# A change to a kernel

A Trainium2 kernel in Tile. Each change is traced through the code before it is run; then its result is given, and at the end why.

## The inputs

From the reference program:

~~~python
D_MODEL = 1024
BATCH = 1
SEQ = 256
DEPTH = 2
N_A_LAYERS = (DEPTH + 1) // 2
N_C_LAYERS = DEPTH // 2
D_FF = 4 * D_MODEL
EPS = 1e-6
NEG = -1e30
CONV_WIDTH = D_MODEL // 2
CONV_GROUPS = 8
CONV_K = 3
MLA_HEADS = 8
MLA_NOPE = 64
MLA_ROPE = 32
MLA_V = 64
MLA_KV_RANK = 256
MLA_Q_RANK = 3 * MLA_KV_RANK
ROPE_THETA = 10000.0
MLA_Q_BLOCK = 128
A_IN = 3 * CONV_WIDTH + MLA_Q_RANK + MLA_KV_RANK + MLA_ROPE
A_MIX = CONV_WIDTH + MLA_HEADS * MLA_V
NSA_HEADS = 16
NSA_GROUPS = 4
NSA_REP = NSA_HEADS // NSA_GROUPS
NSA_DH = 64
CMP_LEN = 32
CMP_STRIDE = 16
SLC_LEN = 64
N_SEL = 16
WINDOW = 512
NSA_Q_BLOCK = 32
FORCE_BONUS = 1e4
KV_W = NSA_GROUPS * NSA_DH
C_MIX = NSA_HEADS * NSA_DH
C_IN = C_MIX + 6 * KV_W + 3 * NSA_HEADS
kernel_name = "hybrid_shortconv_mla_nsa_trunk"
_drawn_inputs = setup_inputs
def setup_inputs(seed: int = 0) -> dict:
    key = jax.random.key(seed)
    ks = jax.random.split(key, 24)
    nA, nC, D = N_A_LAYERS, N_C_LAYERS, D_MODEL
    gain = lambda k, shape: 1.0 + _normal(k, shape, 0.05)
    return {
        "x": _normal(ks[0], (BATCH, SEQ, D), 1.0),
        "norm_mix_pre": gain(ks[1], (DEPTH, D)),
        "norm_mix_post": gain(ks[2], (DEPTH, D)),
        "norm_mlp_pre": gain(ks[3], (DEPTH, D)),
        "norm_mlp_post": gain(ks[4], (DEPTH, D)),
        "mlp_w1": _normal(ks[5], (DEPTH, D, D_FF), D ** -0.5),
        "mlp_w2": _normal(ks[6], (DEPTH, D_FF, D), D_FF ** -0.5),
        "a_w_in": _normal(ks[7], (nA, D, A_IN), D ** -0.5),
        "a_conv_w": _normal(ks[8], (nA, CONV_K, CONV_WIDTH), CONV_K ** -0.5),
        "a_q_norm": gain(ks[9], (nA, MLA_Q_RANK)),
        "a_w_q_up": _normal(ks[10], (nA, MLA_Q_RANK, MLA_HEADS * (MLA_NOPE + MLA_ROPE)), MLA_Q_RANK ** -0.5),
        "a_kv_norm": gain(ks[11], (nA, MLA_KV_RANK)),
        "a_w_kv_up": _normal(ks[12], (nA, MLA_KV_RANK, MLA_HEADS * (MLA_NOPE + MLA_V)), MLA_KV_RANK ** -0.5),
        "a_w_out": _normal(ks[13], (nA, A_MIX, D), A_MIX ** -0.5),
        "c_w_in": _normal(ks[14], (nC, D, C_IN), D ** -0.5),
        "c_cmp_pe_k": _normal(ks[15], (nC, CMP_LEN, NSA_DH), 0.1),
        "c_cmp_w1_k": _normal(ks[16], (nC, CMP_LEN, NSA_DH, NSA_DH), (CMP_LEN * NSA_DH) ** -0.5),
        "c_cmp_w2_k": _normal(ks[17], (nC, NSA_DH, NSA_DH), NSA_DH ** -0.5),
        "c_cmp_pe_v": _normal(ks[18], (nC, CMP_LEN, NSA_DH), 0.1),
        "c_cmp_w1_v": _normal(ks[19], (nC, CMP_LEN, NSA_DH, NSA_DH), (CMP_LEN * NSA_DH) ** -0.5),
        "c_cmp_w2_v": _normal(ks[20], (nC, NSA_DH, NSA_DH), NSA_DH ** -0.5),
        "c_w_out": _normal(ks[21], (nC, C_MIX, D), C_MIX ** -0.5),
    }
def setup_inputs(seed=0):
    import zlib
    import numpy as np
    out = dict(_drawn_inputs(seed))
    spreads = {}
    factors = {'a_q_norm': 7.798, 'a_kv_norm': 4.996, 'c_cmp_pe_k': 8.0}
    for name, (base, spread) in spreads.items():
        noise = np.random.default_rng([zlib.crc32(name.encode()), seed]).standard_normal(out[name].shape)
        drawn = base * np.exp(spread * noise) if base else spread * noise
        out[name] = __import__('jax').numpy.asarray(drawn.astype(out[name].dtype))
    for name, factor in factors.items():
        out[name] = (out[name] * factor).astype(out[name].dtype)
    return out
~~~

## The kernel

This version passes the check below. Parts that the changes do not touch are left out, as marked.

~~~python
import heapq
from contextlib import ExitStack
import numpy as np
import concourse.bass as bass
import concourse.tile as tile
from concourse import mybir
from concourse._compat import with_exitstack
F32 = mybir.dt.float32
F32R = mybir.dt.float32r
AF = mybir.ActivationFunctionType
OP = mybir.AluOpType
AX = mybir.AxisListType
PSUM = bass.MemoryType.PSUM
P = 128
S = 256
D = 1024
EPS = 1e-6
NEG = -1e30
BIG = 3e38
A_HEADS = 8
C_HEADS = 16
GRP = 4
REP = 4
DH = 64
# ... lines 25 to 30 stand in the diff
        self.cp = ctx.enter_context(tc.tile_pool(name="consts", bufs=1))
        self.mp = ctx.enter_context(tc.tile_pool(name="main", bufs=1))
        self.wp = ctx.enter_context(tc.tile_pool(name="weights", bufs=1))
        self.pa = ctx.enter_context(tc.tile_pool(name="acc", bufs=2, space=PSUM))
        self.pt = ctx.enter_context(tc.tile_pool(name="trp", bufs=2, space=PSUM))
        self.pool_no = 0
        self.tmp = []
        self.clk, self.pend, self.seq, self.busy = 0.0, [], 0, False
    def tick(self, ns):
        self.clk += ns
        if self.busy:
            return
        while self.pend and self.pend[0][0] <= self.clk:
            self.pop()
    def pop(self):
        _, _, fn = heapq.heappop(self.pend)
        was, self.busy = self.busy, True
        fn()
        self.busy = was
    def defer(self, ns, fn):
        heapq.heappush(self.pend, (self.clk + ns, self.seq, fn))
        self.seq += 1
    def rxof(self, rx, t):
        self.need(lambda: rx[t] is not None)
        return rx[t]
    def need(self, ready):
        while not ready():
            self.pop()
    def flush(self):
        while self.pend:
            self.pop()
    def mm(self, ps, a, b, start, stop, passes=1):
        self.nc.tensor.matmul(ps, a, b, start=start, stop=stop)
        n = 1
        for d in b.shape[1:]:
            n *= d
        self.tick(passes * max(25.0, n / 2.4 + 2.5))
    def tr(self, dst, src):
        self.nc.tensor.transpose(dst, src, self.ident)
        self.tick(109.0)
    def tr_r(self, dst, src):
        self.nc.tensor.transpose(dst.bitcast(F32R), src, self.ident_r)
        self.tick(56.0)
    def mm3(self, ps, x, w, start, stop):
        (xh, xl), (wh, wl) = x, w
        self.mm(ps, xh, wh, start, False)
        self.mm(ps, xh, wl, False, False)
        self.mm(ps, xl, wh, False, stop)
    def pool(self, name, **kw):
        self.pool_no += 1
        return self.tc.tile_pool(name=f"{name}{self.pool_no}", bufs=1, reuse_waits="tile", **kw)
    def small(self, w, tag, bufs=4):
        return self.mp.tile([P, w], F32, name=tag, tag=tag, bufs=bufs)
    def scratch(self, tag):
        return self.mp.tile([P, 512], F32, name=tag, tag=tag, bufs={"sq": 1, "pst": 2}[tag])
    def trp(self):
        return self.pt.tile([P, 4, P], F32, name="tr", tag="tr", bufs=2)
# ... lines 88 to 102 left out
    def chunk(self, ap, k, n, pool_hi=False, extra=False):
        nc = self.nc
        raw = self.wp.tile([P, 1024], F32, name="raw", tag="raw", bufs=4)[:, :k * n]
        nc.sync.dma_start(raw, ap)
        pool, tag, bufs = (self.xp, "x", XB) if extra else (self.wp, "w", WB)
        hi = pool.tile([P, 1024], F32R, name=tag + "hi", tag=tag + "hi", bufs=bufs)[:, :k * n]
        lo = pool.tile([P, 1024], F32R, name=tag + "lo", tag=tag + "lo", bufs=bufs)[:, :k * n]
        m = k * n // 2
        for i in range(2):
            sl = slice(i * m, (i + 1) * m)
            if pool_hi:
                nc.gpsimd.tensor_scalar(hi[:, sl], raw[:, sl], 1.0, 1.0, OP.mult, OP.mult)
            else:
                nc.scalar.activation(hi[:, sl], raw[:, sl], AF.Copy)
            nc.vector.tensor_tensor(lo[:, sl], raw[:, sl], hi[:, sl].bitcast(F32), op=OP.subtract)
        return hi.rearrange("p (k n) -> p k n", k=k), lo.rearrange("p (k n) -> p k n", k=k)
    def acc(self, i):
        return self.pa.tile([P, 512], F32, name=f"acc{i % 2}", tag=f"acc{i % 2}", bufs=2)
# ... lines 121 to 124 left out
    def kstep(self, ps, x, t, kt, w, i, first, last):
        self.mm3(ps, self.xslice(x, t, kt), (w[0][:, i, :], w[1][:, i, :]), first, last)
    def chunks(self, wname, j, cs, k, n, pool_hi=False, extra=0):
        return [self.chunk(self.A[wname][j, c], k, n, pool_hi, i < extra) for i, c in enumerate(cs)]
    def group(self, x, wname, j, nkt, n, epi, side, k=2, order=(0, 1), cs=None, major="t"):
        for _ in self.group_steps(x, wname, j, nkt, n, epi, side, k, order, cs, major):
            pass
    def group_steps(self, x, wname, j, nkt, n, epi, side, k=2, order=(0, 1), cs=None, major="t"):
        if cs is None:
            cs = self.chunks(wname, j, range(nkt // k), k, n)
        ps = {}
        if major == "t":
            seq = [(t, kt) for t in order for kt in range(nkt)]
        else:
            seq = [(t, c * k + i) for c in range(nkt // k) for t in order for i in range(k)]
        for t, kt in seq:
            if t not in ps:
                ps[t] = self.acc(side)[:, :n]
            self.kstep(ps[t], x, t, kt, cs[kt // k], kt % k, kt == 0, kt == nkt - 1)
            if kt == nkt - 1:
                epi(t, ps[t])
            yield
# ... lines 147 to 153 left out
        for hi, lo, src, gcol in parts:
            nc.scalar.activation(hi, src, AF.Copy, scale=gcol)
        for hi, lo, src, gcol in parts:
            nc.vector.scalar_tensor_tensor(lo, src, gcol, hi.bitcast(F32), OP.mult, OP.subtract)
    def transposed(self, src, gcols, res, q, new=None, n=4):
        new = new or self.xt_tile
        h, l = new("h"), new("l")
        ps = self.trp()
# ... lines 162 to 165 left out
    def xnorm(self, t):
        ms = self.small(2, "ms")
        for i in range(2):
            self.nc.scalar.activation(self.scratch("sq"), self.X[t][:, i * 512:(i + 1) * 512], AF.Square,
                                      scale=1.0 / 32.0, accum_out=ms[:, i:i + 1])
        return self.rstd_of((ms[:, 0:1], ms[:, 1:2]), EPS, "rx")
    def finish(self, t, ps, ms, cg, gp, idx, x, rx):
        nc = self.nc
        with self.tc.high_priority():
            sl = slice(cg * 512, (cg + 1) * 512)
# ... lines 176 to 182 left out
            for i in range(2):
                sl = slice(i * 512, (i + 1) * 512)
# ... lines 185 to 196 left out
    def gain_post(self, i):
        g = self.mp.tile([P, D], F32, name="gpost", tag="gpost", bufs=1)
        self.nc.sync.dma_start(g, self.A["gpost"][i:i + 1, :].to_broadcast([P, D]))
        return g
    def two_sided(self, x, wname, nkt, fin, k=2, tail=4, head=None, ahead=None):
        W = self.A[wname]
        ps = [[None, None], [None, None]]
        begun = set()
        if head is not None:
            ps[0], done = head
            begun |= {(0, 0), (0, 1)}
        else:
            done = 0
        def steps(c, cg, t, w):
            if ps[cg][t] is None:
                ps[cg][t] = self.acc(cg)
            for i in range(k):
                kt = c * k + i
                self.kstep(ps[cg][t], x, t, kt, w, i, (cg, t) not in begun, kt == nkt - 1)
                begun.add((cg, t))
        body = (nkt - tail) // k
        for c in range(body):
            for cg in range(2):
                if cg == 0 and c < done:
                    continue
                w = self.chunk(W[cg, c], k, 512)
                for t in range(2):
                    steps(c, cg, t, w)
        cs = [(c, cg, self.chunk(W[cg, c], k, 512)) for cg in range(2) for c in range(body, nkt // k)]
        if ahead is not None:
            ahead()
        for t in range(2):
            ms = self.small(2, "ms")
            for c, cg, w in cs:
                steps(c, cg, t, w)
                if c == nkt // k - 1:
                    fin(t, ps[cg][t], ms, cg)
    def w1_ahead(self, layer):
        self.open_extra()
        self.ahead = self.chunks(f"w1_{layer}", 0, range(4), 2, 512, extra=XB)
    def mlp(self, layer, x, rx, fin):
        nc, A = self.nc, self.A
# ... lines 239 to 267 left out
    def mixer_a(self, x, rx, fin):
        nc, A = self.nc, self.A
        with ExitStack() as st:
# ... lines 271 to 285 left out
            with self.pool("lc") as cpool:
# ... lines 287 to 321 left out
                qT = lp.tile([96, A_HEADS, S], F32, name="qT")
                kT = lp.tile([96, A_HEADS, S], F32, name="kT")
                ready = {}
                def heads_t(src, dst, j, t, name):
                    def fn():
                        pt = self.trp()
# ... lines 328 to 336 left out
                def epi_q(j):
                    def epi(t, ps):
                        q4 = qs[t][:, 4 * j:4 * j + 4, :]
                        p4 = ps.rearrange("p (h d) -> p h d", h=4)
                        qr = lp.tile([P, 128], F32, name="qr", tag="qr", bufs=2).rearrange("p (h d) -> p h d", h=4)
                        nc.scalar.activation(qr, p4[:, :, 64:96], AF.Copy, scale=rq[t])
                        nc.scalar.activation(q4[:, :, 0:64], p4[:, :, 0:64], AF.Copy, scale=rq[t])
                        self.rope(q4[:, :, 64:96], qr, rope_t[:, t], 4)
                        self.defer(3500.0, heads_t(qs, qT, j, t, "q"))
                    return epi
                def epi_k(t, ps):
                    nc.scalar.activation(ks[t][:, :, 0:64], ps.rearrange("p (h d) -> p h d", h=8), AF.Copy,
                                         scale=rkv[t])
                def epi_v(t, ps):
                    nc.vector.tensor_scalar(vs[t], ps.rearrange("p (h d) -> p h d", h=8), rkv[t], None, OP.mult)
                self.open_extra()
                cs = self.start(x)
# ... lines 354 to 367 left out
            mixT = [[None, None], [None, None]]
            mla = [[ap.tile([P, 4, P], F32R, name=f"ml{c}{t}") for c in "hl"] for t in range(2)]
            yps = [None]
            def head_qk(h):
                pr = []
                sc = pp.tile([P, 512], F32, name="sc", tag="sc", bufs=1)
                sps = [sc[:, 0:128], sc[:, 128:384]]
                for t in range(2):
                    self.need(lambda: ("q", h // 4, t) in ready and ("k", h // 4, t) in ready)
                    self.mm(sps[t], qT[:, h, t * P:(t + 1) * P], kT[:, h, :(t + 1) * P], True, True, 4)
                for t in range(2):
                    nk = (t + 1) * P
                    nm, sm, rs = self.small(1, "nm"), self.small(1, "sm"), self.small(1, "rs")
                    pb = ap.tile([P, nk], F32, name=f"pb{t}", tag=f"pb{t}", bufs=2)
                    nc.vector.tensor_tensor_reduce(pb, sps[t], mask[:, 256 - nk:], -1.0, BIG, OP.add, OP.min, nm)
                    nc.scalar.activation(pb, pb, AF.Exp, bias=nm, scale=-1.0, accum_out=sm)
                    nc.vector.reciprocal(rs, sm)
                    nc.gpsimd.tensor_scalar(pb, pb, rs, 1.0, OP.mult, OP.mult)
                    pr.append(pb)
                self.defer(3400.0, lambda: head_t(h, pr))
# ... lines 388 to 395 left out
            def head_pv(h, psb):
                if h % 2 == 0:
                    yps[0] = pp.tile([P, 512], F32, name="yp", tag="yp", bufs=1)[:, :256]
# ... lines 399 to 413 left out
            def epi_hv(t, ps):
                u = ap.tile([P, 512], F32, name="cu", tag="cu", bufs=2)
                nc.vector.scalar_tensor_tensor(u, ps, self.rxof(rx, t), gcs[t], OP.mult, OP.mult)
                def later():
                    pt = self.trp()
# ... lines 419 to 423 left out
            def epi_gb(t, ps):
# ... lines 425 to 433 left out
                def later():
                    pt = self.trp()
# ... lines 436 to 441 left out
                    nc.vector.tensor_tensor(ml, cv, mh.bitcast(F32), op=OP.subtract)
                    mixT[t][1] = (mh, ml)
                self.defer(1500.0, later)
            self.group(x, "a_in", 3, 8, 512, epi_gb, 1)
            gp = self.gain_post(0)
            self.two_sided(mixT, "a_out", 8, lambda *a: fin(*a, gp), ahead=lambda: self.w1_ahead(0))
    def rope(self, dst, src, tab, h):
# ... lines 449 to 452 left out
        x1, x2 = src[:, :, 0:16], src[:, :, 16:32]
        nc.gpsimd.tensor_tensor(a[:, :, 0:16], x2, sin, op=OP.mult)
        nc.gpsimd.tensor_tensor(a[:, :, 16:32], x1, sin, op=OP.mult)
        nc.vector.tensor_tensor(dst[:, :, 0:16], x1, cos, op=OP.mult)
        nc.vector.tensor_tensor(dst[:, :, 16:32], x2, cos, op=OP.mult)
        nc.vector.tensor_tensor(dst[:, :, 0:16], dst[:, :, 0:16], a[:, :, 0:16], op=OP.subtract)
        nc.vector.tensor_tensor(dst[:, :, 16:32], dst[:, :, 16:32], a[:, :, 16:32], op=OP.add)
    def compress_blocks(self, pool, pp, z, tok, t):
        nc = self.nc
        pt = self.trp()
        for g in range(GRP):
            self.tr(pt[:, g, :], tok[:, g, :])
        nc.scalar.activation(z[0:64, 0:4, t * P:(t + 1) * P], pt[0:64], AF.Copy)
        lo = max(t * P - 1, 0)
        nc.vector.tensor_copy(z[64:128, 0:4, lo:(t + 1) * P - 1], pt[64:128, :, 1 - t:])
    def compress(self, pool, pp, z, w1, name, hout):
        nc = self.nc
        ph = pp.tile([P, 512], F32, name="sc", tag="sc", bufs=2)
        for i in range(16):
            self.mm(ph[0:64, 0:75], w1[:, i, :], z[:, :, 2 * i:2 * i + 225:16], i == 0, i == 15, 4)
        b = pool.tile([64, 1], F32, name=name + "b")
        nc.vector.tensor_copy(b, ph[0:64, 60:61])
        xx = pool.tile([64, 60], F32, name=name + "x")
        nc.vector.tensor_scalar(xx, ph[0:64, 0:60], b, None, OP.add)
        y = pool.tile([64, 60], F32, name=name + "y")
        nc.vector.tensor_tensor(y, xx, xx, op=OP.mult)
        nc.vector.tensor_scalar(y, y, 0.044715, 1.0, OP.mult, OP.add)
        nc.vector.tensor_tensor(y, y, xx, op=OP.mult)
        nc.scalar.activation(y, y, AF.Exp, scale=-2.0 * 0.7978845608028654)
        nc.vector.tensor_scalar(y, y, 1.0, None, OP.add)
        nc.vector.reciprocal(y, y)
        hout(xx.rearrange("p (g n) -> p g n", g=GRP), y.rearrange("p (g n) -> p g n", g=GRP))
    def mixer_c(self, x, rx, fin):
        nc, A = self.nc, self.A
        with ExitStack() as st:
            lp = st.enter_context(self.pool("ca"))
            pp = st.enter_context(self.pool("caps", space=PSUM))
            cbias = lp.tile([P, 2, C_HEADS, 16], F32, name="cbias")
# ... lines 491 to 503 stand in the diff
            rq = [None, None]
            q1cs = []
            def rq_of(t):
                if rq[t] is None:
                    rq[t] = self.mp.tile([P, 1], F32, name=f"rq8{t}")
                    nc.vector.tensor_scalar(rq[t], self.rxof(rx, t), 0.125, None, OP.mult)
                return rq[t]
            with self.pool("cmp") as kp:
                tok = [kp.tile([P, 8, P], F32, name=f"tok{t}") for t in range(2)]
                w1 = [kp.tile([P, 16, 64], F32, name="cw1_" + n) for n in "kv"]
                z = [kp.tile([P, 5, S], F32, name="z_" + n) for n in "kv"]
                w2k = kp.tile([64, P], F32, name="w2k")
                w2v = kp.tile([64, 64], F32, name="w2v")
                hk = kp.tile([64, GRP, NCMP], F32, name="hk")
                hv = kp.tile([64, GRP, 3, 16], F32, name="hv")
                nc.gpsimd.memset(hv, 0.0)
                left = [0]
                def epi_c(t, ps):
                    src = ps.rearrange("p (b d) -> p b d", b=8)[:, :, None, :].to_broadcast([P, 8, 2, 64])
                    nc.scalar.activation(tok[t].rearrange("p b (c d) -> p b c d", c=2), src, AF.Copy, scale=self.rxof(rx, t))
                    for i in range(2):
                        def fn(i=i):
                            self.compress_blocks(kp, pp, z[i], tok[t][:, 4 * i:4 * i + 4, :], t)
# ... lines 527 to 529 left out
                def fold(i):
                    if i == 0:
                        self.compress(kp, pp, z[0], w1[0], "ck", out_k)
                        self.defer(3500.0, last_k)
                    else:
                        self.compress(kp, pp, z[1], w1[1], "cv", out_v)
                        self.defer(3500.0, last_v)
                def out_k(xx, y):
                    nc.vector.tensor_tensor(hk, xx, y, op=OP.mult)
                def out_v(xx, y):
                    for c in range(3):
                        nc.vector.tensor_tensor(hv[:, :, c, 0:NCMP], xx, y, op=OP.mult)
                def last_k():
                    ph = pp.tile([P, 512], F32, name="sc", tag="sc", bufs=2)
                    self.mm(ph[:, 0:60], w2k, hk.rearrange("p g n -> p (g n)"), True, True, 4)
                    pk = ph[:, 0:60].rearrange("p (g n) -> p g n", g=GRP)
                    nc.scalar.activation(kc[:, :, 0, 0:NCMP], pk, AF.Copy)
                    nc.vector.tensor_tensor(kc[:, :, 1, 0:NCMP], pk, kc[:, :, 0, 0:NCMP].bitcast(F32),
                                            op=OP.subtract)
                    left[0] += 1
                def last_v():
                    ph = pp.tile([P, 512], F32, name="sc", tag="sc", bufs=2)
# ... lines 552 to 562 stand in the diff
                    h = kp.tile([P, 8, 2, 64], F32R, name="kdh", tag="kdh", bufs=1)
                    l = kp.tile([P, 8, 2, 64], F32R, name="kdl", tag="kdl", bufs=1)
                    nc.scalar.activation(h, p8[:, :, None, :].to_broadcast([P, 8, 2, 64]), AF.Copy, scale=self.rxof(rx, t))
                    for c in range(2):
                        nc.vector.scalar_tensor_tensor(l[:, :, c, :], p8, self.rxof(rx, t), h[:, :, c, :].bitcast(F32),
                                                       OP.mult, OP.subtract)
                    def later(src, dst, br):
                        pt = self.trp()
                        for g in range(GRP):
                            self.tr_r(pt[:, g, :], src[:, br * 4 + g].rearrange("p c d -> p (c d)"))
                        if br == 0:
                            nc.scalar.activation(dst[:, :, br, t, :], pt, AF.Copy)
                        else:
                            nc.vector.tensor_copy(dst[:, :, br, t, :], pt)
                        left[0] += 1
                    for i, (src, dst) in enumerate(((h, kTh), (l, kTl))):
                        for br in range(2):
                            self.defer(2200.0 + 1200.0 * i + 600.0 * br,
# ... lines 581 to 593 stand in the diff
                def epi_g(t, ps):
                    e = kp.tile([P, 48], F32, name="ge", tag="ge", bufs=1)
                    nc.scalar.activation(e, ps, AF.Copy, scale=self.rxof(rx, t))
                    nc.scalar.activation(e, e, AF.Exp, scale=-1.0)
                    nc.vector.tensor_scalar(e, e, 1.0, None, OP.add)
                    g2 = gates[t].rearrange("p a b -> p (a b)")
                    nc.vector.reciprocal(g2, e)
                    nc.vector.tensor_scalar(g2[:, 0:16], g2[:, 0:16], has[:, t:t + 1], None, OP.mult)
                cs = self.ahead
                for i, n in enumerate("kv"):
                    nc.sync.dma_start(w1[i], A["cw1_" + n])
                    nc.sync.dma_start(z[i][:, 4, :], A["pe_" + n])
                nc.sync.dma_start(w2k, A["w2k"])
                nc.sync.dma_start(w2v, A["w2v"])
                nc.sync.dma_start(has, A["has"])
                nc.sync.dma_start(cbias, A["cbias"])
                self.group(x, "c_in", 0, 8, 512, epi_c, 0, cs=cs)
# ... lines 611 to 617 stand in the diff
            def epi_q(j):
                def epi(t, ps):
                    q8 = qp.tile([P, 8, P], F32R, name="q8", tag="q8", bufs=1)
                    p8 = ps.rearrange("p (h d) -> p h d", h=8)
                    r = rq_of(t)
                    nc.scalar.activation(q8[:, :, 0:64], p8, AF.Copy, scale=r)
                    nc.vector.scalar_tensor_tensor(q8[:, :, 64:128], p8, r, q8[:, :, 0:64].bitcast(F32),
                                                   OP.mult, OP.subtract)
                    def later(i):
                        pt = self.trp()
                        for r in range(4):
                            self.tr_r(pt[:, r, :], q8[:, 4 * i + r, :])
                        nc.scalar.activation(qT[t][2 * j + i], pt, AF.Copy)
                        got.add((2 * j + i, t))
                    for i in range(2):
# ... lines 633 to 678 stand in the diff
                                                   OP.add, OP.min, nm[:, br:br + 1])
# ... lines 680 to 694 stand in the diff
                for b in range(n):
                    self.tr(pt[:, b, :], pb[:, b * P:(b + 1) * P])
                nc.scalar.activation(ph[:, :, r, :], pt[:, 0:n, :], AF.Copy)
                nc.vector.tensor_tensor(pl[:, :, r, :], pt[:, 0:n, :], ph[:, :, r, :].bitcast(F32), op=OP.subtract)
            def unit_pv(gp, g, t):
                par, nb = g % 2, t + 1
                ph, pl = pts[g, t]
# ... lines 702 to 723 stand in the diff
                        nc.scalar.activation(m2, y, AF.Copy)
# ... lines 725 to 767 stand in the diff
        for h in range(8):
            g, r = 2 * gp + h // 4, h % 4
            self.mm(sp[:, h * 32:(h + 1) * 32], qT[g][:, r, :], kc[:, g].rearrange("p c n -> p (c n)"), True, True, 4)
        s3 = qp.tile([P, 8, 16], F32, name="cs3", tag="cs3", bufs=2)
        nc.vector.tensor_reduce(s3, sp[:, 0:256].rearrange("p (h c n) -> p h n c", h=8, c=2), AX.X, OP.add)
        nc.vector.tensor_tensor(s3, s3, cbias[:, 8 * gp:8 * gp + 8, :], op=OP.add)
        m = self.small(8, "cmx")
        nc.vector.tensor_reduce(m, s3, AX.X, OP.max)
        nc.vector.tensor_tensor(s3, s3, m[:, :, None].to_broadcast([P, 8, 16]), op=OP.subtract)
        nc.scalar.activation(s3, s3, AF.Exp)
        z = self.small(8, "csm")
        nc.vector.tensor_reduce(z, s3, AX.X, OP.add)
        nc.vector.reciprocal(z, z)
        nc.vector.tensor_tensor(z, z, gates[:, 0, 8 * gp:8 * gp + 8], op=OP.mult)
        nc.vector.tensor_tensor(s3, s3, z[:, :, None].to_broadcast([P, 8, 16]), op=OP.mult)
        pc = qp.tile([P, 8, 3, 16], F32R, name="cpc", tag="cpc", bufs=2)
        nc.scalar.activation(pc[:, :, 0:3:2, :], s3[:, :, None, :].to_broadcast([P, 8, 2, 16]), AF.Copy)
        nc.vector.tensor_tensor(pc[:, :, 1, :], s3, pc[:, :, 0, :].bitcast(F32), op=OP.subtract)
        def later(i):
            pt = self.trp()
            for r in range(4):
                self.tr_r(pt[0:48, r, :], pc[:, 4 * i + r].rearrange("p c n -> p (c n)"))
            o = qp.tile([48, 512], F32R, name="ptc", tag="ptc", bufs=4)
            nc.scalar.activation(o.rearrange("p (a b) -> p a b", a=4), pt[0:48], AF.Copy)
            ptc[2 * gp + i, t] = o
        return [lambda i=i: later(i) for i in range(2)]
    def start(self, x):
        nc, A = self.nc, self.A
        W = A["a_in"]
        cs = []
        with self.pool("init") as ip:
            raws = [ip.tile([P, 8, P], F32, name=f"x0{t}") for t in range(2)]
            def part(t, q):
                nc.sync.dma_start(raws[t][:, 4 * q:4 * q + 4, :], A["xT"][t, :, 4 * q:4 * q + 4, :])
                h, l = self.xt_tile("h"), self.xt_tile("l")
                self.split_scaled_([(h[:, i, :], l[:, i, :], raws[t][:, 4 * q + i, :],
                                    self.cols[:, 4 * q + i:4 * q + i + 1]) for i in range(4)])
                x[t][q] = (h, l)
            part(0, 0)
            cs.append(self.chunk(W[0, 0], 2, 512, pool_hi=True))
            part(1, 0)
            cs.append(self.chunk(W[0, 1], 2, 512, pool_hi=True))
            part(0, 1)
            part(1, 1)
            cs.append(self.chunk(W[0, 2], 2, 512, extra=True))
            cs.append(self.chunk(W[0, 3], 2, 512))
        for t in range(2):
            nc.sync.dma_start(self.X[t], A["x"][t * P:(t + 1) * P, :])
            self.rx0[t] = self.xnorm(t)
        nc.sync.dma_start(self.ident, A["ident"])
        nc.scalar.activation(self.ident_r, self.ident, AF.Copy)
        return cs
    def run(self):
        nc, A = self.nc, self.A
# ... lines 822 to 826 left out
        nc.scalar.activation(self.small(1, "warm"), self.mhalf, AF.Exp)
        nc.sync.dma_start(self.cols, A["cols"])
        self.X = [self.mp.tile([P, D], F32, name=f"X{t}") for t in range(2)]
        x, rx = [[None, None], [None, None]], [None, None]
        self.rx0 = rx
        with self.tc.manual_schedule(engines={mybir.EngineType.PE}):
            for layer in range(2):
                for part in range(2):
                    idx = 2 * layer + part + 1
                    nx, nrx = [[None, None], [None, None]], [None, None]
                    def fin(t, ps, ms, cg, gp, idx=idx, nx=nx, nrx=nrx):
                        self.finish(t, ps, ms, cg, gp, idx, nx, nrx)
                    if part == 1:
                        self.mlp(layer, x, rx, fin)
                    elif layer == 0:
# ... lines 842 to 844 left out
                    x, rx = nx, nrx
# ... lines 846 to 854 left out
def _pack(i):
# ... lines 856 to 883 left out
    order = [kvs[:, j] for j in (0, 1, 2, 4)]
# ... lines 885 to 902 left out
    live = ki <= qi
# ... lines 904 to 906 left out
    bias = np.where(live[:, None, :], -(slopes[None, :, None] * dist[:, None, :]), f(NEG)).astype(f)
# ... lines 908 to 919 left out
def kernel(**inputs):
# ... lines 921 to 924 left out
    A, arrays = {}, {}
    for k, v in packed.items():
        arrays["in_" + k] = v
        A[k] = nc.dram_tensor("in_" + k, v.shape, mybir.dt.from_np(v.dtype), kind="ExternalInput").ap()
# ... lines 929 to 933 left out
~~~

## The check

Each version is built for the chip and then run in the instruction-level simulator with its race detector on. The run must end, and the outputs must be finite and agree with the reference within bounds. A version can fail by a data race, a semaphore race, a deadlock, NaN or inf, wrong values, a read of memory that it has not written, or a refusal by the build. The simulator fills memory that was never written with NaN and refuses most reads of bytes that still belong to an earlier tile. Tile gives a tile its slot at its first write; tiles of one tag take their slots in the order in which the code first writes them, while other ready work may be reordered; a deadlock over slots is found when the kernel is built.

## Change 1, to the kernel above

~~~diff
--- before.py
+++ after.py
@@ -25,6 +25,10 @@
 NCMP = 15
 WB = 5
 XB = 3
+LAG = 5
+PBN = 6
+PVN = (4, 4, 4, 4, 6, 8)
+FILL = (650.0, 650.0, 650.0, 650.0, 650.0, 650.0, 650.0, 650.0, 1300.0, 1300.0, 1300.0, 1300.0)
 class Trunk:
     def __init__(self, ctx, tc, A, out):
         self.tc, self.nc, self.A, self.out = tc, tc.nc, A, out
@@ -491,13 +495,11 @@
             has = lp.tile([P, 2], F32, name="has")
             kTh = lp.tile([P, GRP, 2, 2, P], F32R, name="kTh")
             kTl = lp.tile([P, GRP, 2, 2, P], F32R, name="kTl")
-            vh = [lp.tile([P, 4, 256], F32R, name=f"vh{t}") for t in range(2)]
-            vl = [lp.tile([P, 4, 256], F32R, name=f"vl{t}") for t in range(2)]
-            for v in vh + vl:
-                nc.gpsimd.memset(v[:, :, 64:192].bitcast(F32), 0.0)
+            vh = [lp.tile([P, 4, P], F32R, name=f"vh{t}") for t in range(2)]
+            vl = [lp.tile([P, 4, P], F32R, name=f"vl{t}") for t in range(2)]
             kc = lp.tile([P, GRP, 2, 16], F32R, name="kc")
             nc.gpsimd.memset(kc.bitcast(F32), 0.0)
-            vcs = lp.tile([48, GRP, P], F32R, name="vcs")
+            vcs = lp.tile([48, GRP, 64], F32R, name="vcs")
             nc.gpsimd.memset(vcs.bitcast(F32), 0.0)
             qT = [[lp.tile([P, 4, P], F32R, name=f"qT{t}{j}") for j in range(4)] for t in range(2)]
             gates = [lp.tile([P, 3, C_HEADS], F32, name=f"gates{t}") for t in range(2)]
@@ -552,11 +554,9 @@
                     for g in range(GRP):
                         self.mm(ph[0:48, g * 64:(g + 1) * 64], hv[:, g].rearrange("p c n -> p (c n)"), w2v,
                                 True, True, 4)
-                    for par in range(2):
-                        dst = vcs.rearrange("p (a b) d -> p a b d", b=2)[:, :, par, 64 * par:64 * par + 64]
-                        src = ph[0:48, 0:256].rearrange("p (a b d) -> p a b d", a=2, b=2)[:, :, par, :]
-                        nc.scalar.activation(dst, src, AF.Copy)
-                        nc.vector.tensor_tensor(dst[32:48], src[32:48], dst[32:48].bitcast(F32), op=OP.subtract)
+                    src = ph[0:48, 0:256].rearrange("p (g d) -> p g d", g=GRP)
+                    nc.scalar.activation(vcs, src, AF.Copy)
+                    nc.vector.tensor_tensor(vcs[32:48], src[32:48], vcs[32:48].bitcast(F32), op=OP.subtract)
                     left[0] += 1
                 def epi_k(t, ps):
                     p8 = ps.rearrange("p (b d) -> p b d", b=8)
@@ -581,13 +581,11 @@
                                        lambda src=src, dst=dst, br=br: later(src, dst, br))
                 def epi_v(br):
                     def epi(t, ps):
-                        p4 = ps[:, 0:256].rearrange("p (a b d) -> p a b d", a=2, b=2)
-                        h4 = vh[t][:, 2 * br:2 * br + 2].rearrange("p a (c d) -> p a c d", c=4)
-                        l4 = vl[t][:, 2 * br:2 * br + 2].rearrange("p a (c d) -> p a c d", c=4)
-                        nc.scalar.activation(h4[:, :, 0:4:3, :], p4, AF.Copy, scale=self.rxof(rx, t))
-                        for b in range(2):
-                            nc.vector.scalar_tensor_tensor(l4[:, :, 3 * b, :], p4[:, :, b, :], self.rxof(rx, t),
-                                                           h4[:, :, 3 * b, :].bitcast(F32), OP.mult, OP.subtract)
+                        h2 = vh[t][:, 2 * br:2 * br + 2].rearrange("p a d -> p (a d)")
+                        l2 = vl[t][:, 2 * br:2 * br + 2].rearrange("p a d -> p (a d)")
+                        nc.scalar.activation(h2, ps[:, 0:256], AF.Copy, scale=self.rxof(rx, t))
+                        nc.vector.scalar_tensor_tensor(l2, ps[:, 0:256], self.rxof(rx, t), h2.bitcast(F32),
+                                                       OP.mult, OP.subtract)
                         if br == 0:
                             epi_g(t, ps[:, 256:304])
                     return epi
@@ -611,7 +609,6 @@
                 self.close_extra()
                 self.group(x, "c_in", 1, 8, 512, epi_k, 1)
                 self.group(x, "c_v0", 0, 8, 304, epi_v(0), 0)
-                self.group(x, "c_v1", 0, 8, 256, epi_v(1), 1, k=4)
                 self.need(lambda: left[0] == 10)
             qp = st.enter_context(self.pool("cq"))
             got = set()
@@ -633,46 +630,79 @@
                         self.defer(1800.0 + 600.0 * i, lambda i=i: later(i))
                 return epi
             self.group(x, "c_in", 2, 8, 512, epi_q(0), 0, order=(1, 0))
-            q1 = self.group_steps(x, "c_in", 3, 8, 512, epi_q(1), 0, order=(1, 0))
             mixT = [[None, None], [None, None]]
-            out_ps = {}
-            def out_steps():
-                cs = self.chunks("c_out", 0, range(2), 2, 512, True)
-                for t in (1, 0):
-                    out_ps[t] = self.acc(0)
-                    for kt in range(4):
-                        self.kstep(out_ps[t], mixT, t, kt, cs[kt // 2], kt % 2, kt == 0, False)
+            ready, out_ps, out_cs = {}, {}, {}
+            gp_ = self.gain_post(2)
+            vcs_ = self.chunks("c_v1", 0, range(2), 4, 256)
+            qcs = []
+            def out_steps(cg, t, cs):
+                if (cg, t) not in out_ps:
+                    out_ps[cg, t] = self.acc(cg)
+                for c in cs:
+                    if (cg, c) not in out_cs:
+                        out_cs[cg, c] = self.chunk(A["c_out"][cg, c], 2, 512)
+                    for i in range(2):
+                        self.kstep(out_ps[cg, t], mixT, t, 2 * c + i, out_cs[cg, c], i, 2 * c + i == 0, 2 * c + i == 7)
                         yield
-            fills = [q1, out_steps()]
+                if cs[-1] == 3:
+                    if cg == 0:
+                        out_ms[t] = self.small(2, "ms")
+                    fin(t, out_ps[cg, t], out_ms[t], cg, gp_)
+            out_ms = {}
+            def q1_steps(t):
+                if not qcs:
+                    qcs.extend(self.chunks("c_in", 3, range(4), 2, 512))
+                yield from self.group_steps(x, "c_in", 3, 8, 512, epi_q(1), 0, order=(t,), cs=qcs)
+            def mixed(t, gp):
+                return lambda: (t, gp) in ready and self.clk >= ready[t, gp]
+            def always():
+                return True
+            fills = [("vw", always, self.group_steps(x, "c_v1", 0, 8, 256, epi_v(1), 0, k=4, order=(1, 0), cs=vcs_)),
+                     ("q1", always, q1_steps(1)),
+                     ("q0", always, q1_steps(0)),
+                     ("a1", mixed(1, 0), out_steps(0, 1, (0, 1))),
+                     ("a0", mixed(0, 0), out_steps(0, 0, (0, 1))),
+                     ("b1", always, out_steps(1, 1, (0, 1))),
+                     ("c1", mixed(1, 1), out_steps(0, 1, (2, 3))),
+                     ("d1", always, out_steps(1, 1, (2, 3))),
+                     ("b0", mixed(0, 1), out_steps(1, 0, (0, 1))),
+                     ("c0", always, out_steps(0, 0, (2, 3))),
+                     ("d0", always, out_steps(1, 0, (2, 3)))]
             credit = [0.0]
-            def fill(which, ns):
-                if fills[which] is None:
-                    return
+            def step():
+                try:
+                    next(fills[0][2])
+                except StopIteration:
+                    fills.pop(0)
+            def fill(ns):
                 credit[0] += ns
                 while credit[0] > 0:
-                    try:
-                        next(fills[which])
-                    except StopIteration:
-                        fills[which] = None
+                    if not fills or not fills[0][1]():
+                        credit[0] = 0.0
                         return
-                    credit[0] -= 650.0
-            heads = [(gp, g, t, r) for gp in range(2) for g in (2 * gp, 2 * gp + 1) for t in (1, 0)
+                    was = self.clk
+                    step()
+                    credit[0] -= self.clk - was
+            def force(name):
+                while any(n == name for n, _, _ in fills):
+                    step()
+            heads = [(gp, g, t, r) for gp in range(2) for t in (1, 0) for g in (2 * gp, 2 * gp + 1)
                      for r in range(REP)]
             ptc, yps, biases, pts, pvq, waiting = {}, {}, {}, {}, [], []
             def head_qk(gp, g, t, r):
                 self.need(lambda: (g, t) in got)
-                if (g, "b") not in biases:
-                    b = biases[g, "b"] = qp.tile([P, REP, 256], F32, name="bias", tag="bias", bufs=2)
+                if g not in biases:
+                    b = biases[g] = qp.tile([P, REP, 256], F32, name="bias", tag="bias", bufs=2)
                     nc.sync.dma_start(b, A["bias"][:, g])
-                bias = biases[g, "b"]
+                bias = biases[g]
                 h, nk = 4 * g + r, (t + 1) * P
                 nb = t + 1
                 sp = pp.tile([P, 512], F32, name="sc", tag="sc", bufs=2)[:, :2 * nk]
                 for i, k in enumerate((kTh, kTl)):
                     self.mm(sp, qT[t][g][:, r, :], k[:, g, :, 0:nb, :].rearrange("p a b c -> p a (b c)"),
                             i == 0, i == 1)
-                pb = qp.tile([P, 2 * nk], F32, name=f"pbn{t}", tag=f"pbn{t}", bufs=4)
-                nm, sm, cf = self.small(2, "nm2"), self.small(2, "sm2"), self.small(2, "cf2")
+                pb = qp.tile([P, 512], F32, name="pbn", tag="pbn", bufs=PBN)[:, :2 * nk]
+                nm, sm = self.small(2, "nm2"), self.small(2, "sm2")
                 for br in range(2):
                     sl = slice(br * nk, (br + 1) * nk)
                     nc.vector.tensor_tensor_reduce(pb[:, sl], sp[:, sl], bias[:, r, 256 - nk:], -1.0, BIG,
@@ -680,15 +710,15 @@
                     nc.scalar.activation(pb[:, sl], pb[:, sl], AF.Exp, bias=nm[:, br:br + 1], scale=-1.0,
                                          accum_out=sm[:, br:br + 1])
                 nc.vector.reciprocal(sm, sm)
-                nc.vector.tensor_tensor(cf, gates[t][:, 1:3, h], sm, op=OP.mult)
                 for br in range(2):
                     sl = slice(br * nk, (br + 1) * nk)
-                    nc.gpsimd.tensor_scalar(pb[:, sl], pb[:, sl], cf[:, br:br + 1], 1.0, OP.mult, OP.mult)
+                    nc.gpsimd.tensor_scalar(pb[:, sl], pb[:, sl], sm[:, br:br + 1], gates[t][:, 1 + br, h:h + 1],
+                                            OP.mult, OP.mult)
                 return pb
             def head_t(gp, g, t, r, pb):
                 n = 2 * (t + 1)
                 if r == 0:
-                    pts[g, t] = [qp.tile([P, n, 4, P], F32R, name=f"pt{c}{t}", tag=f"pt{c}{t}", bufs=1)
+                    pts[g, t] = [qp.tile([P, 4, 4, P], F32R, name=f"pt{c}", tag=f"pt{c}", bufs=2)[:, 0:n]
                                  for c in "hl"]
                 ph, pl = pts[g, t]
                 pt = self.trp()
@@ -702,22 +732,23 @@
                 mms = []
                 for b in range(2 * nb):
                     br, kb = b // nb, b % nb
-                    vs = slice(par * P, (par + 1) * P)
+                    vs = slice(64 * par, 64 * par + 64)
                     sh, sl = vh[kb][:, br * 2 + gp, vs], vl[kb][:, br * 2 + gp, vs]
                     mh, ml = [q[:, b].rearrange("p a b -> p (a b)") for q in (ph, pl)]
                     mms += [(sh, mh), (sl, mh), (sh, ml)]
                 mms.append((vcs[:, g, :], ("ptc", g, t)))
                 for i, (a, b) in enumerate(mms):
-                    pvq.append((gp, g, t, a, b, par == 0 and i == 0, par == 1 and i == len(mms) - 1))
+                    pvq.append((gp, g, t, a, b, i == 0, i == len(mms) - 1))
             def pv(n):
                 for _ in range(min(n, len(pvq))):
                     gp, g, t, a, b, first, last = pvq.pop(0)
-                    if first:
+                    par = g % 2
+                    if first and par == 0:
                         yps[gp, t] = self.acc(1)
                     if isinstance(b, tuple):
                         b = ptc[g, t]
-                    self.mm(yps[gp, t], a, b, first, last)
-                    if last:
+                    self.mm(yps[gp, t][64 * par:64 * par + 64, :], a, b, first, last)
+                    if last and par == 1:
                         mh, ml = self.xt_tile("h"), self.xt_tile("l")
                         m2 = mh.rearrange("p a b -> p (a b)")
                         y = yps[gp, t]
@@ -725,43 +756,34 @@
                         nc.vector.tensor_tensor(ml.rearrange("p a b -> p (a b)"), y, m2.bitcast(F32),
                                                 op=OP.subtract)
                         mixT[t][gp] = (mh, ml)
-            LAG = 5
-            seq = heads + [None] * (LAG + 4)
-            prob, late, fns = {}, [], []
-            for i, hd in enumerate(seq):
-                if hd is not None:
-                    gp, g, t, r = hd
-                    if g % 2 == 0 and t == 1 and r == 0:
+                        ready[t, gp] = self.clk + 1500.0
+            late, prob, fns = [], {}, []
+            for i in range(len(heads) + LAG + 8):
+                if i < len(heads):
+                    gp, g, t, r = heads[i]
+                    if i % 8 == 0:
                         if gp == 1:
-                            while fills[0] is not None:
-                                fill(0, 650.0)
-                            credit[0] = 0.0
-                        for tt in (1, 0):
-                            self.need(lambda: (2 * gp, tt) in got and (2 * gp + 1, tt) in got)
-                            fns += self.cmp_scores(qp, pp, qT[tt], kc, cbias[:, tt], gates[tt], gp, tt, ptc)
-                    prob[i] = head_qk(*hd)
-                pv(4 if hd is not None else 8)
-                if i < 16:
-                    fill(0, 900.0 if i < 12 else 0.0)
-                elif i >= 24:
-                    fill(1, 450.0)
+                            force(f"q{t}")
+                        self.need(lambda: (2 * gp, t) in got and (2 * gp + 1, t) in got)
+                        fns = self.cmp_scores(qp, pp, qT[t], kc, cbias[:, t], gates[t], gp, t, ptc)
+                    prob[i] = head_qk(*heads[i])
+                if late and i >= LAG + 3:
+                    force("vw")
+                pv(PVN[i // 8])
+                fill(FILL[i // 4])
                 while late:
                     unit_pv(*late.pop())
-                if fns and i in (5, 6, 7, 8, 23, 24, 25, 26):
+                if i < len(heads) and i % 8 in (5, 6):
                     fns.pop(0)()
                 j = i - LAG
                 if 0 <= j < len(heads):
                     head_t(*heads[j], prob.pop(j))
                     if heads[j][3] == REP - 1:
                         late.append(heads[j][:3])
-            while late:
-                unit_pv(*late.pop())
             pv(len(pvq))
-            while fills[1] is not None:
-                fill(1, 650.0)
-        gp_ = self.gain_post(2)
-        self.two_sided(mixT, "c_out", 8, lambda *a: fin(*a, gp_),
-                       head=([out_ps[0], out_ps[1]], 2), ahead=lambda: self.w1_ahead(1))
+            while fills:
+                step()
+        self.w1_ahead(1)
     def cmp_scores(self, qp, pp, qT, kc, cbias, gates, gp, t, ptc):
         nc = self.nc
         sp = pp.tile([P, 512], F32, name="sc", tag="sc", bufs=2)
~~~

### Trace

1. The hunks, in order.
- Constants: `LAG`, `PBN`, `PVN`, `FILL` are new. `WB = 5` and `XB = 3` stay.
- `vh`/`vl` shrink to [128,4,128] and lose the zero memset. `vcs` becomes [48,4,64].
- `last_v` writes `vcs` with one copy and one subtract.
- `epi_v` writes `h2` and `l2` contiguously.
- The `c_v1` group leaves the `cmp` pool.
- `fills` becomes an eleven-entry queue: `vw`, `q1`, `q0`, `a1`, `a0`, `b1`, `c1`, `d1`, `b0`, `c0`, `d0`. It touches tags `acc0`, `acc1`, `whi`, `wlo`, `raw`.
- `heads` runs t outside g. `pbn` is one tag with 6 slots, and `pth`/`ptl` have 2 slots each.
- The softmax scaling uses two pointer scalars on GpSimd.
- `pv` writes 64 partitions of a bank per head group.
- The main loop is rewritten, and `two_sided` for `c_out` is replaced by the fills and `self.w1_ahead(1)`.

2. V layout. `h2` is `vh[t][:, 2*br:2*br+2]` flattened to 256 columns, fed from `ps[:, 0:256]`. Head group g = 2·gp+par sits at column g·64. The read `vh[kb][:, br*2+gp, 64*par:64*par+64]` names that same column. All four slots of `vh` are written, two per branch, so the missing memset leaves nothing unwritten. `vcs` is written whole on 48 rows, and rows 32:48 are then replaced by the low part. This closes.

3. Does moving `c_v1` leave a late read? `epi_v(1)` uses no `kp` tile, because `epi_g` runs only for `br == 0`. `left` counts 1+1+8 = 10, and V adds none. The first unit ends when j=3, at i=8. At i=9 `late` is set and `i >= LAG + 3`, so `force("vw")` runs before `unit_pv`. The first `pv` reads come at i=10. This closes.

4. `pbn`: at iteration i, tiles i-5 to i are live, since `head_t` of i-5 runs at the end of i. That is 6 tiles in `PBN = 6` slots. Bias needs g=0 and g=1 over i=0..15, two slots, then g=2 and g=3. `ptc` is made at i%8 = 5 and 6, before the unit's last multiply reads it. Indices reach i = 44: `PVN[5]` and `FILL[11]` both exist. In bytes per partition, `pt*` goes from 24 KiB to 32 KiB, `vh`/`vl` from 16 to 8, and `pbn` stays at 12. Space closes.

5. GpSimd `tensor_scalar` now takes `sm[:, br:br+1]` and `gates[t][:, 1+br, h:h+1]`. Both are fp32 [128,1] in SBUF. The gate columns 16:48 come from the reciprocal in `epi_g`. The product equals the old `cf`. This closes.

6. Half-bank outputs. `yps[gp,t][64*par:...]` with `first` per g opens two groups in one bank. The Trainium skill's PSUM page says that a first matmul clears bits over the bank times the quadrants written. Partitions 0–63 and 64–127 are different quadrants, so neither group loses its bits. Is a float32r output starting at partition 64 accepted? The TensorE page takes the column tile from the output's start partition at 0/32/64/96, while the PSUM page remarks that float32r forces the full column mask. Whether the builder objects is not printed. This remains possible, not shown.

7. PSUM slots. `acc0` takes vw(1), vw(0), q1, q0, out(0,1), out(0,0). The last two stay open together, in two slots. `acc1` takes the four `yps` tiles plus out(1,1) and out(1,0). Entry b1 can overlap one open `yps`. Entry b0 comes after d1, which closes out(1,1), and after `mixed(0,1)`, so `yps[1,0]` has been evacuated. This closes.

8. Weight slots. `out_steps` calls `self.chunk(A["c_out"][cg, c], 2, 512)` with `extra=False`, so the tags are `whi` and `wlo` with `bufs=WB`, that is 5. Each chunk is 2·512 = 1024 columns, one slot. The cached `out_cs[cg, c]` is used by t=1 and again by t=0. By queue order:
- a1 writes (0,0) and (0,1). a0 reads them last, so both slots come free.
- b1 writes (1,0) and (1,1). Their second reader is b0: live 2.
- c1 writes (0,2) and (0,3). Their second reader is c0: live 4.
- d1 writes (1,2), whose second reader is d0: live 5.
- d1 then asks for (1,3): a sixth live tile in 5 slots.

9. Can any of the five come free first? The oldest is (1,0). Its release needs every accessor, including `kstep(out_ps[1, 0], ..., out_cs[1, 0], ...)` in b0. The list places b0 after d1. `step` always takes `fills[0]` and pops it only on `StopIteration`, so b0 starts only after d1 has emitted all its matmuls. Could the scheduler move b0's matmuls ahead? The layers run under `self.tc.manual_schedule(engines={mybir.EngineType.PE})`, which holds PE to code order.
So d1's matmul on (1,3) waits for `whi` of (1,3). That write waits for the slot of (1,0), and the slot waits for b0's matmul, which stands behind d1's on PE. The cycle closes on itself.

10. Does timing change this? `FILL`, `mixed` and the credit only decide when the steps of the entries run; they do not alter the order of the entries. If the loop ends early, `while fills: step()` runs the same sequence. Older users of the tag (`c_v1`, `qcs`) are finished by then and only hand their slots over. The removed `two_sided` with its tail held at most 4 chunks in `cs` at once, which agrees with `WB = 5` passing before. The extra pool's 3 slots are not used by these chunks.

11. Remaining places. `out_ms[t]` is set in c1 and c0 before d1 and d0 read it. `fin` gets both halves in order cg 0, then 1. `self.w1_ahead(1)` comes after all fills and adds no earlier demand.

12. Weighing. The certain fault is the sixth live weight chunk in a five-slot tag, with the release behind the waiter on a fixed PE order. It holds on every schedule and the build meets it when slots are given out. The only competitor is a refusal of the float32r output at partition 64, which would come earlier but rests on an unprinted rule. The forecast is a deadlock over the weight slots.

Verdict before the run: it deadlocks (chance of passing: 4 in 100).

### Result

The version deadlocked.

~~~text
DeadlockException: Deadlock detected!
Tile gpost_5199 (needed by I-5200, InstDMACopy from kernel.py::203) is waiting for a slot of tag 'gpost' (without tag= or offset=, a tile's tag is its name) of pool 'main' (bufs=1); all of that tag's slots are held by gpost_3845.
Tile whi_5034 (needed by I-5036, InstActivation from kernel.py::120) is waiting for a slot of tag 'whi' (without tag= or offset=, a tile's tag is its name) of pool 'weights' (bufs=5); all of that tag's slots are held by whi_4924, whi_4943, whi_4971, whi_4991, whi_5015.
Tile raw_5188 (needed by I-5189, InstDMACopy from kernel.py::110) is waiting for a slot of tag 'raw' (without tag= or offset=, a tile's tag is its name) of pool 'weights' (bufs=4); all of that tag's slots are held by raw_5032, raw_5164, raw_5172, raw_5180.
If the tiles on a line above must be live at the same time, raise bufs= for their tag or give some of them another tag.
  line 952, in kernel: with tile.TileContext(nc) as tc:
~~~

## Trying a fix

Steps 8 and 9 found this: `whi_5034` is chunk (1,3) of d1, and its holders 4924, 4943, 4971, 4991 and 5015 are (1,0), (1,1), (0,2), (0,3) and (1,2), five of bufs=5. The `gpost` and `raw` lines follow from it. Running b0 before d1 frees (1,0) and (1,1).

~~~diff
--- before.py
+++ after.py
@@ -665,6 +665,6 @@
                      ("b1", always, out_steps(1, 1, (0, 1))),
                      ("c1", mixed(1, 1), out_steps(0, 1, (2, 3))),
+                     ("b0", mixed(0, 1), out_steps(1, 0, (0, 1))),
                      ("d1", always, out_steps(1, 1, (2, 3))),
-                     ("b0", mixed(0, 1), out_steps(1, 0, (0, 1))),
                      ("c0", always, out_steps(0, 0, (2, 3))),
                      ("d0", always, out_steps(1, 0, (2, 3)))]
~~~

Live chunks become 2 after b1, 4 after c1, 2 after b0, 4 after d1, so five slots suffice. Both `acc1` slots hold out(1,1) and out(1,0) from b0 on, but the last `yps` is already traced and evacuated. `fin` still finishes t=1 before t=0. No space is added. The remaining risks lie in values or races that the build stop hid, above all the half-bank outputs at partition 64. Chance of passing: 80 in 100.

The patched version was refused by the build.

~~~text
DOES NOT COMPILE: (Matmult: I-4329)Source Kernel "kernel:"File "kernel.py",line 67 [INTERNAL_ERROR] [NCC_IXCG864] ISA check failed
 6# 0x000055E7A501759B in bin/walrus_driver
[cut]
~~~

### A second try, on top of the first

The run shows the slot deadlock gone and a second fault that it hid: step 6's open case. The message names Matmult I-4329, line 67, the call in `mm`; NCC_IXCG864 gives no reason and is cut. `self.mm(yps[gp, t][64 * par:64 * par + 64, :], ...)` starts a float32r output at partition 64 for odd g, where the PSUM page has float32r force the full column mask. That is likely the refusal. The repair needs outputs from partition 0 without the zero padding. Each g gets its own bank and multiplies both heads' 128 V columns; only its own 64 rows are copied out, on the same partitions. The third bank must wait for a copy into `xt_tile` slots, whose count is left out; x may hold them, so q0 is forced first.

~~~diff
--- before.py
+++ after.py
@@ -733,9 +733,9 @@
                 for b in range(2 * nb):
                     br, kb = b // nb, b % nb
-                    vs = slice(64 * par, 64 * par + 64)
+                    vs = slice(0, P)
                     sh, sl = vh[kb][:, br * 2 + gp, vs], vl[kb][:, br * 2 + gp, vs]
                     mh, ml = [q[:, b].rearrange("p a b -> p (a b)") for q in (ph, pl)]
                     mms += [(sh, mh), (sl, mh), (sh, ml)]
-                mms.append((vcs[:, g, :], ("ptc", g, t)))
+                mms.append((vcs[:, 2 * gp:2 * gp + 2, :].rearrange("p a d -> p (a d)"), ("ptc", g, t)))
                 for i, (a, b) in enumerate(mms):
                     pvq.append((gp, g, t, a, b, i == 0, i == len(mms) - 1))
@@ -744,18 +744,23 @@
                     gp, g, t, a, b, first, last = pvq.pop(0)
                     par = g % 2
-                    if first and par == 0:
-                        yps[gp, t] = self.acc(1)
+                    if first:
+                        if (g, t) == (0, 0):
+                            force("q0")
+                        yps[g, t] = self.acc(1)
                     if isinstance(b, tuple):
                         b = ptc[g, t]
-                    self.mm(yps[gp, t][64 * par:64 * par + 64, :], a, b, first, last)
-                    if last and par == 1:
-                        mh, ml = self.xt_tile("h"), self.xt_tile("l")
-                        m2 = mh.rearrange("p a b -> p (a b)")
-                        y = yps[gp, t]
+                    self.mm(yps[g, t], a, b, first, last)
+                    if last:
+                        if par == 0:
+                            mixT[t][gp] = (self.xt_tile("h"), self.xt_tile("l"))
+                        mh, ml = mixT[t][gp]
+                        rows = slice(64 * par, 64 * par + 64)
+                        m2 = mh.rearrange("p a b -> p (a b)")[rows]
+                        l2 = ml.rearrange("p a b -> p (a b)")[rows]
+                        y = yps[g, t][rows]
                         nc.scalar.activation(m2, y, AF.Copy)
-                        nc.vector.tensor_tensor(ml.rearrange("p a b -> p (a b)"), y, m2.bitcast(F32),
-                                                op=OP.subtract)
-                        mixT[t][gp] = (mh, ml)
-                        ready[t, gp] = self.clk + 1500.0
+                        nc.vector.tensor_tensor(l2, y, m2.bitcast(F32), op=OP.subtract)
+                        if par == 1:
+                            ready[t, gp] = self.clk + 1500.0
             late, prob, fns = [], {}, []
             for i in range(len(heads) + LAG + 8):
~~~

Every PV matmul again writes 128 partitions from 0, the form the earlier kernel built. The wrong half of each bank is finite and never read. No SBUF is added. Eight `yps` tiles pass through the two `acc1` slots, each copied before the next but one; out(1,1) may hold one slot, and b0 still starts after the last `yps`. The risks are the left-out `xt_tile` count and another refusal hidden behind this one. Chance of passing: 80 in 100.

The patched version passed the check.

The pass confirms the whole-partition `yps` output for this check; it was not run on a chip. The patch cures both build stops. The try's words "a float32r output" are false: `acc` makes an `F32` tile and the operands are `F32R`. Given up are the shared bank and some freedom to place q0. The early `force("q0")` guesses at left-out lines, and no run tested it alone.

## Why change 1 failed

The rule, from the check's statement on slots and the message, is that a tag cannot hold more live tiles than its slots. PE keeps the code's order under `manual_schedule`, so a reader that stands behind the waiter releases nothing. Before the change, `two_sided` used each body chunk for both t at once and kept four tail chunks.

The runs showed a second fault. The Trainium skill's PSUM page says that float32r matmuls force the full column mask, and its TensorE page takes the column tile from the output's start partition. The likely rule is that a matmul with float32r operands starts its output at partition 0. The refusal gave no reason, but it was gone once the outputs started there. The same patch also widened each output from 64 to 128 partitions. The earlier kernel was protected by zero padding, which let each of these matmuls write all 128 partitions.

On a chip. The build stops while the instructions are being ordered, so no program exists and nothing reaches a chip.

The trace in hindsight. The forecast was right. Step 8 decided it by counting to "a sixth live tile in 5 slots", and step 9 tied the release to PE order. Step 9 follows only the oldest chunk; the other four also wait for b0, c0 or d0.

False words: step 6 asks about "a float32r output", and step 12 repeats it. `acc` allocates the PSUM tile as `F32`; only the operands are `F32R`. Step 12 says that the refusal "would come earlier", but the build met the slots first and refused the matmul only after the order of the fills was mended. Step 1 calls `LAG` new, but the diff removes `LAG = 5` from `mixer_c`; the name only moved to module level with the same value.

The doubt of step 6 was worth keeping. The first patched build was refused at the call in `mm`, and the patched version, with every `yps` output starting at partition 0, passed. The counts in steps 3, 4 and 10 hold on recount.

To carry over. When a change caches loaded chunks for a second user later in a fixed PE order, walk that order and count the live chunks per tag. Then check that a release comes before the request that exceeds `bufs`. A second doubt in the trace stays open until a build gets past the first fault.
